# A change to a kernel

A Trainium2 kernel in raw Bass. Each change is traced through the code before it is run; then its result is given, and at the end why.

## The inputs

From the reference program:

~~~python
D_MODEL = 1024
BATCH = 1
SEQ = 512
DEPTH = 1
N_META = 16
BLOCK = 128
PAD = BLOCK - N_META
HEAD_DIM = 64
N_HEADS_A = 8
N_KV_A = 2
GROUP_A = N_HEADS_A // N_KV_A
WINDOW = 128
N_HEADS_B = 8
T5_BUCKETS = 32
T5_MAX_DIST = 128
PEER_HEADS = 8
PEER_NKEYS = 128
PEER_EXPERTS = PEER_NKEYS * PEER_NKEYS
PEER_DQ = 256
PEER_TOPK = 16
PEER_CHUNK = 128
LN_EPS = 1e-5
NEG = -1e30
DEEPNORM_ALPHA = (2 * DEPTH) ** 0.25
DEEPNORM_BETA = (8 * DEPTH) ** -0.25
FORGET_BIAS = 3.0
W_QA = N_HEADS_A * HEAD_DIM
W_KA = N_KV_A * HEAD_DIM
W_B = N_HEADS_B * HEAD_DIM
IN_SIZES = (W_QA, W_KA, W_KA, W_B, W_B, W_B, N_HEADS_B, D_MODEL, D_MODEL)
IN_VALUE_COLS = (False, False, True, False, False, True, False, False, False)
IN_COLS = W_QA + 2 * W_KA + 3 * W_B + N_HEADS_B + 2 * D_MODEL
kernel_name = 'hybrid_swa_fox_peer_block'
_drawn_inputs = setup_inputs
def setup_inputs(seed: int = 0) -> dict:
    key = jax.random.key(seed)
    ks = jax.random.split(key, 24)
    f32 = jnp.float32
    D = D_MODEL
    beta = DEEPNORM_BETA
    nrm = lambda k, shape, s: jax.random.normal(k, shape, f32) * s
    x = nrm(ks[0], (BATCH, SEQ, D), 1.0)
    meta_tokens = nrm(ks[1], (N_META, D), 1.0)
    emb_ln_g = 1.0 + nrm(ks[2], (D,), 0.02)
    emb_ln_b = nrm(ks[3], (D,), 0.02)
    rel_bias = nrm(ks[4], (T5_BUCKETS, N_HEADS_A), 0.5)
    in_keys = jax.random.split(ks[5], len(IN_SIZES))
    w_in = jnp.concatenate(
        [nrm(kk, (DEPTH, D, n), D ** -0.5 * (beta if isv else 1.0))
         for kk, n, isv in zip(in_keys, IN_SIZES, IN_VALUE_COLS)], axis=-1)
    b_in = nrm(ks[6], (DEPTH, IN_COLS), 0.02)
    f0 = W_QA + 2 * W_KA + 3 * W_B
    b_in = b_in.at[:, f0:f0 + N_HEADS_B].add(FORGET_BIAS)
    attn_sinks = nrm(ks[7], (DEPTH, N_HEADS_A), 0.5)
    w_pa = nrm(ks[8], (DEPTH, W_QA, D), W_QA ** -0.5 * beta)
    w_pb = nrm(ks[9], (DEPTH, W_B, D), W_B ** -0.5 * beta)
    w_o = nrm(ks[10], (DEPTH, D, D), D ** -0.5 * beta)
    ln1_g = 1.0 + nrm(ks[11], (DEPTH, D), 0.02)
    ln1_b = nrm(ks[12], (DEPTH, D), 0.02)
    peer_wq = nrm(ks[13], (DEPTH, D, PEER_HEADS * PEER_DQ), D ** -0.5)
    peer_subkeys = nrm(ks[14], (DEPTH, PEER_HEADS, 2, PEER_NKEYS, PEER_DQ // 2), (PEER_DQ // 2) ** -0.5)
    peer_u = nrm(ks[15], (DEPTH, PEER_EXPERTS, D), D ** -0.5 * beta)
    peer_v = nrm(ks[16], (DEPTH, PEER_EXPERTS, D), beta)
    ln2_g = 1.0 + nrm(ks[17], (DEPTH, D), 0.02)
    ln2_b = nrm(ks[18], (DEPTH, D), 0.02)
    return {'x': x, 'meta_tokens': meta_tokens, 'emb_ln_g': emb_ln_g, 'emb_ln_b': emb_ln_b,
            'rel_bias': rel_bias, 'w_in': w_in, 'b_in': b_in, 'attn_sinks': attn_sinks,
            'w_pa': w_pa, 'w_pb': w_pb, 'w_o': w_o, 'ln1_g': ln1_g, 'ln1_b': ln1_b,
            'peer_wq': peer_wq, 'peer_subkeys': peer_subkeys, 'peer_u': peer_u, 'peer_v': peer_v,
            'ln2_g': ln2_g, 'ln2_b': ln2_b}
def setup_inputs(seed=0):
    import zlib
    import numpy as np
    out = dict(_drawn_inputs(seed))
    spreads = {}
    factors = {'meta_tokens': 21.143,
     'rel_bias': 3.852,
     'attn_sinks': 64.0,
     'ln2_g': 8.243,
     'ln2_b': 8.334}
    for name, (base, spread) in spreads.items():
        noise = np.random.default_rng([zlib.crc32(name.encode()), seed]).standard_normal(out[name].shape)
        drawn = base * np.exp(spread * noise) if base else spread * noise
        out[name] = __import__('jax').numpy.asarray(drawn.astype(out[name].dtype))
    for name, factor in factors.items():
        out[name] = (out[name] * factor).astype(out[name].dtype)
    return out
~~~

## The kernel

This version passes the check below. Parts that the changes do not touch are left out, as marked.

~~~python
from contextlib import ExitStack
import numpy as np
import concourse.bass as bass
from concourse import mybir
P = 128
D = 1024
SEQ = 512
META = 16
COLS = SEQ + META
HALF = COLS // 2
KT = D // P
NBLK = SEQ // P
HEADS = 8
HD = 64
NKEYS = 128
TOPK = 16
BUCKETS = 32
EPS = 1e-5
ALPHA = 2.0 ** 0.25
NEG = -1e30
LOWEST = -3.0e38
GATE_SCALE = 2.0 ** 15
RING = 4
N_PROJ = 19
N_MERGE = 24
N_OUT = 8
N_PQ = 16
FIRST_MERGE = N_PROJ
N_GATE = 2 * (KT - 1)
UNIT_TILES = 2
FIRST_MIX = FIRST_MERGE + N_GATE
FIRST_OUT = FIRST_MERGE + N_MERGE
FIRST_PQ = FIRST_OUT + N_OUT
FIRST_U = FIRST_PQ + N_PQ
FIRST_V = FIRST_U + NKEYS
UNITS = 2 * NBLK * HEADS
DENSE = SEQ - P
LAST = FIRST_V + NKEYS
CHUNK = 8
BATCHES = (NBLK - 1) * P // CHUNK
STORED = 32
STORES = DENSE // STORED
VGROUP = 8
GATHERS = 8
SLOTS = HEADS * TOPK
UNIT_FIRST = ([FIRST_PQ + 4 + 2 * h for h in range(HEADS)] + [FIRST_U + 8 + 2 * h + h // 4 for h in range(HEADS)] +
              [FIRST_U + 30 + 4 * h for h in range(HEADS)] + [FIRST_U + 66 + 7 * h // 2 for h in range(HEADS)])
UNIT_SECOND = [n + (1 if k < 2 * HEADS else 2) for k, n in enumerate(UNIT_FIRST)]
DECODE = [4, 25, 61, 93]
TURN = [None, 29, 65, 99]
BATCH_AT = [31 + 2 * b for b in range(16)] + [67 + 2 * b for b in range(16)] + [100 + b for b in range(16)]
DOT, AXPY = 0, 1
ITEMS = ([(DOT, j) for j in range(SLOTS // 2)] +
         [it for j in range(SLOTS // 2) for it in ((DOT, SLOTS // 2 + j), (AXPY, j))] +
         [(AXPY, SLOTS // 2 + j) for j in range(SLOTS // 2)])
DOTS_DONE = [max(i + 1 for i, it in enumerate(ITEMS) if it == (DOT, j)) for j in range(SLOTS)]
COEF = 32
def items_per_step():
# ... lines 59 to 75 left out
    for s in range(9, 2 * NKEYS - 4):
        room += 0.98 * tensor[s] - vector[s]
        most = 2 if s < NKEYS else len(ITEMS)
        while room > 0 and counts[s] < most and sum(counts) < len(ITEMS):
            counts[s] += 1
            room -= 1.22 if sum(counts) <= 3 * SLOTS // 4 else 1.29
        room = min(room, 1.2)
    last = 2 * NKEYS - 5
    while sum(counts) < len(ITEMS):
        counts[last] += 1
        last -= 1
    return counts
AHEAD = 3
ITEMS_AT = [0]
# ... lines 90 to 95 left out
ALU = mybir.AluOpType
ACT = mybir.ActivationFunctionType
AX = mybir.AxisListType
C_ID, C_MASK, C_IOTA, C_IOTA16, C_EPS, C_ONE = 0, 128, 256, 384, 400, 401
C_COLS = 402
class Chain:
    def __init__(self, eng, sem):
        self.eng, self.sem, self.n, self.past = eng, sem, 0, 0
    def mark(self, ins):
        ins.then_inc(self.sem, 1)
        self.n += 1
    def settle(self):
        self.eng.wait_ge(self.sem, self.n + self.past)
    def settle_apart(self, memset, spare):
        self.settle()
        memset(spare, 0.0)
    def link(self, ins):
        self.mark(ins)
        self.settle()
    def loop(self, i, each):
        self.start, self.each, self.past = self.n, each, i * each
    def end(self, times):
        assert self.n - self.start == self.each, (self.n - self.start, self.each)
        self.n = self.start + self.each * times
        self.past = 0
def unit_of(u):
    window = u < UNITS // 2
    n, h = (u % (UNITS // 2)) // HEADS, u % HEADS
    tile, half = (h % 4, h // 4) if window else (h // 2, h % 2)
    return window, n, h, tile, half
def pieces_of(u):
    window, n, _, _, _ = unit_of(u)
    if window:
        return [(0, META, None), (META, P, 0)] if n == 0 else [(0, P, n - 1), (P, P, n)]
    return [(0, META, None)] + [(META + P * b, P, b) for b in range(n + 1)]
def width_of(u):
    c, k, _ = pieces_of(u)[-1]
    return c + k
PAIRED = UNITS // 2
STEPS = [(u, u + 1) for u in range(0, PAIRED, 2)] + [(u,) for u in range(PAIRED, UNITS)]
N_STEPS = len(STEPS)
def placed(s):
    return [(u, i * width_of(u)) for i, u in enumerate(STEPS[s])]
def pieces_at(s):
    return [(u, first + c, keys, b) for u, first in placed(s) for c, keys, b in pieces_of(u)]
def has_meta(s):
    return sum(b is None for _, _, _, b in pieces_at(s))
def tiles_before(s):
    return min(KT * N_GATE, UNIT_TILES * sum(len(x) for x in STEPS[:s]))
def slab_ended(s):
    done, before = tiles_before(s + 1) // KT, tiles_before(s) // KT
    return done - 1 if 0 <= s < N_STEPS and done > before else None
def block_ended(s):
    return STEPS[s][-1] // HEADS if 0 <= s < N_STEPS and STEPS[s][-1] % HEADS == HEADS - 1 else None
def build(nc, x, meta, consts, buckets, outside, norm_cols, b_cols, rel_bias, sinks, w_proj, w_merge, w_out,
          w_pq, subkeys, u_exp, v_exp, u_rows, norm_rows, out):
    ctx = ExitStack()
    with ctx:
        def sem(name):
            return ctx.enter_context(nc.semaphore(name))
        def place(stack, **specs):
            return [stack.enter_context(nc.sbuf_tensor(n, s, t)) for n, (s, t) in specs.items()]
        cst, ncol, bcol = place(ctx, cst=([P, C_COLS], F32), ncol=([P, 4 * KT], F32), bcol=([P, N_PROJ + 16], F32))
        raw, hi, lo = place(ctx, raw=([P, RING, D], F32), hi=([P, RING, D], F32R), lo=([P, RING, D], F32R))
        with ExitStack() as s:
            tok, gain_shift = place(s, tok=([P, NBLK, D], F32), gain_shift=([P, 2, D], F32))
        hT_hi, hT_lo = place(ctx, hT_hi=([P, KT, COLS], F32R), hT_lo=([P, KT, COLS], F32R))
        ident = cst[:, C_ID:C_ID + P]
        mask = cst[:, C_MASK:C_MASK + P]
        mean_of, = place(ctx, mean_of=([P, P], F32R))
        iota16 = cst[:, C_IOTA16:C_IOTA16 + TOPK]
        eps = cst[:, C_EPS:C_EPS + 1]
        one = cst[:, C_ONE:C_ONE + 1]
        spare, = place(ctx, spare=([P, 1], F32))
        with ExitStack() as s:
            biasA, qaT = place(s, biasA=([P, HEADS, 2 * P], F32), qaT=([P, 4, SEQ], F32))
        with ExitStack() as s:
            late_gates, = place(s, late_gates=([P, N_GATE // 2, SEQ], F32))
        acc, = place(ctx, acc=([P, KT, SEQ], F32))
        with ExitStack() as s:
# ... lines 176 to 179 left out
        with ExitStack() as s:
            oT_hi, oT_lo = place(s, oT_hi=([P, 2, 4, SEQ], F32R), oT_lo=([P, 2, 4, SEQ], F32R))
            with ExitStack() as t:
# ... lines 183 to 188 left out
                with ExitStack() as v:
                    relb, buck, wrow = place(v, relb=([BUCKETS, HEADS], F32), buck=([BUCKETS, 3 * P], F32),
                                             wrow=([HEADS, 2, 3 * P], F32))
                early_gates, = place(t, early_gates=([P, N_GATE // 2, SEQ], F32))
            gate, mix = place(s, gate=([P, 2, 2, SEQ], F32), mix=([P, 2, 2, SEQ], F32))
            m_hi, m_lo = place(s, m_hi=([P, KT, SEQ], F32R), m_lo=([P, KT, SEQ], F32R))
# ... lines 195 to 231 left out
        psS = ctx.enter_context(nc.psum_tensor("psS", [P, 2, 2 * SEQ], F32))
        psT = ctx.enter_context(nc.psum_tensor("psT", [P, 2 * SEQ], F32))
        psO = ctx.enter_context(nc.psum_tensor("psO", [P, 2, SEQ], F32))
        banks = [psS[:, 0, 0:SEQ], psS[:, 0, SEQ:], psS[:, 1, 0:SEQ], psS[:, 1, SEQ:],
                 psT[:, 0:SEQ], psT[:, SEQ:], psO[:, 0, :], psO[:, 1, :]]
        def out_bank(m):
            return (m + 4) % KT
        wide = [psS[:, 0, :], psS[:, 1, :], psT[:, :], psO[:, :, :].rearrange("p o q -> p (o q)")]
        w_dram = nc.dram_tensor("w_dram", [P, HEADS, 3 * P], F32).ap()
        c_dram = nc.dram_tensor("c_dram", [HEADS, COLS], F32).ap()
        sc_dram = nc.dram_tensor("sc_dram", [NBLK, P, 2 * HEADS * NKEYS], F32).ap()
        gelu_dram = nc.dram_tensor("gelu_dram", [NKEYS, P, DENSE], F32).ap()
        gates_dram = nc.dram_tensor("gates_dram", [STORES, P, NKEYS, STORED], F32).ap()
# ... lines 245 to 255 left out
        s_mm, nmax_done, exp_done, p_done, p_turned, pT_done, pM_done = (
            sem("s_mm"), sem("nmax_done"), sem("exp_done"), sem("p_done"), sem("p_turned"), sem("pT_done"), sem("pM_done"))
        pv_mm, o_hi_done, o_lo_done = sem("pv_mm"), sem("o_hi_done"), sem("o_lo_done")
        gate_in_done = sem("gate_in_done")
# ... lines 260 to 281 left out
        act_step, dve_step = sem("act_step"), sem("dve_step")
        block = ctx.enter_context(nc.Block())
        def slab_source(n):
            if n < FIRST_MERGE:
                return w_proj[n]
            if n < FIRST_OUT:
                return w_merge[n - FIRST_MERGE]
            if n < FIRST_PQ:
                return w_out[n - FIRST_OUT]
            if n < FIRST_U:
                return w_pq[n - FIRST_PQ]
            if n < FIRST_V:
                return u_exp[n - FIRST_U]
            return v_exp[n - FIRST_V]
        def load(sp, n):
            if n >= RING:
                sp.wait_ge(lo_done, n - RING + 1)
            sp.dma_start(raw[:, n % RING, :], slab_source(n)).then_inc(landed[n % RING], 16)
        def split_hi(act, n):
            act.wait_ge(landed[n % RING], 16 * (n // RING + 1))
            if n >= RING:
                act.wait_ge(slab_used, n - RING + 1)
            nc.scalar.activation(hi[:, n % RING, :], raw[:, n % RING, :], ACT.Copy).then_inc(hi_done, 1)
        def split_lo(dve, n):
            dve.wait_ge(hi_done, n + 1)
            nc.vector.tensor_tensor(lo[:, n % RING, :], raw[:, n % RING, :], hi[:, n % RING, :].bitcast(F32),
                                    ALU.subtract).then_inc(lo_done, 1)
        def split_product(out_ap, w_h, w_l, x_h, x_l, start, stop):
            nc.tensor.matmul(out_ap, w_h, x_l, start=start, stop=False)
            nc.tensor.matmul(out_ap, w_l, x_h, start=False, stop=False)
            return nc.tensor.matmul(out_ap, w_h, x_h, start=False, stop=stop)
        def slab_parts(slot, k):
            return hi[:, slot, k * P:(k + 1) * P], lo[:, slot, k * P:(k + 1) * P]
        def gate_input(v):
            half = N_GATE // 2
            return early_gates[:, v, :] if v < half else late_gates[:, v - half, :]
        def exp_count(s):
            return sum(2 if unit_of(u)[0] else 1 for step in STEPS[:s + 1] for u in step)
        def meta_count(s):
            return sum(has_meta(t) > 0 for t in range(s + 1))
        @block.sync
        def _(sp):
# ... lines 324 to 327 left out
            sp.dma_start(ncol[:, :], norm_cols).then_inc(cst_in, 16)
            sp.dma_start(bcol[:, :], b_cols).then_inc(cst_in, 16)
            for n in range(RING):
                load(sp, n)
# ... lines 332 to 400 left out
        def _(act):
            own = Chain(act, act_step)
            act.wait_ge(norm_done, 1)
            nc.scalar.activation(rs[:, 0, :], mv[:, :, 1], ACT.Sqrt, bias=eps).then_inc(std_done, 1)
            for n in range(AHEAD):
                split_hi(act, n)
            for k in range(KT):
                act.wait_ge(turned, k + 1)
                if k >= 2:
                    act.wait_ge(hT_lo_done, k - 1)
                nc.scalar.activation(xT[:, k % 2, :], psS[:, k % 2, 0:COLS], ACT.Identity, scale=ncol[:, k:k + 1],
                                     bias=ncol[:, KT + k:KT + k + 1]).then_inc(xT_done, 1)
                act.wait_ge(xT_done, k + 1)
                nc.scalar.activation(hT_hi[:, k, :], xT[:, k % 2, :], ACT.Copy).then_inc(hT_hi_done, 1)
            for n in range(N_PROJ):
                split_hi(act, n + AHEAD)
                if n == 1:
                    act.wait_ge(z_done, 1)
                    own.link(nc.scalar.activation(logf[:, 1, :], logf[:, 0, :], ACT.Abs))
                    own.link(nc.scalar.activation(logf[:, 2, :], logf[:, 1, :], ACT.Exp, scale=-1.0))
                    nc.scalar.activation(logf[:, 3, :], logf[:, 2, :], ACT.Ln, bias=one[0:HEADS, :]).then_inc(soft_done, 1)
            for b in range(NBLK + 1):
                act.wait_ge(v_turned, b + 1)
                if b < NBLK:
                    nc.scalar.activation(vN[:, b, :], psS[:, b % 2, 0:640], ACT.Copy).then_inc(v_ready, 1)
                else:
                    nc.scalar.activation(vM[:, :], psT[0:META, 0:640], ACT.Copy).then_inc(v_ready, 1)
            for s in range(N_STEPS + 4):
                if s < N_STEPS:
                    act.wait_ge(nmax_done, s + 1)
                    if s >= 2:
                        act.wait_ge(p_turned, s - 1)
                    for u, first in placed(s):
                        window, n, h, tile, half = unit_of(u)
                        if window:
                            nc.scalar.activation(sexp[:, u:u + 1], snk[:, 0, h:h + 1], ACT.Exp,
                                                 bias=nmax[:, u:u + 1]).then_inc(exp_done, 1)
                        cols = slice(first, first + width_of(u))
                        nc.scalar.activation(pexp[:, s % 2, cols], psS[:, s % 2, cols], ACT.Exp,
                                             bias=nmax[:, u:u + 1], accum_out=rsum[:, 0, u:u + 1]).then_inc(exp_done, 1)
                v = slab_ended(s - 1)
                if v is not None:
                    act.wait_ge(slab_used, FIRST_MERGE + v + 1)
                    tile = N_PROJ + 8 * (v % 2) + v // 2
                    nc.scalar.activation(gate_input(v), psS[:, v % 2, SEQ:], ACT.Identity,
                                         bias=bcol[:, tile:tile + 1]).then_inc(gate_in_done, 1)
                if 1 <= s <= N_STEPS:
                    act.wait_ge(p_turned, s)
                    if s >= 3:
                        act.wait_ge(pv_mm, s - 2)
                    cols = P * sum(b is not None for _, _, _, b in pieces_at(s - 1))
                    nc.scalar.activation(pT[:, (s - 1) % 2, 0:cols], psT[:, 0:cols], ACT.Copy).then_inc(pT_done, 1)
                    if has_meta(s - 1):
                        cols = P * has_meta(s - 1)
                        nc.scalar.activation(pM[:, (s - 1) % 2, :, :].rearrange("p g q -> p (g q)")[:, 0:cols],
                                             psT[0:META, SEQ:SEQ + cols], ACT.Copy).then_inc(pM_done, 1)
                v = slab_ended(s)
                if v is not None:
                    split_hi(act, FIRST_MERGE + v + AHEAD)
                w = block_ended(s - 3)
                if w is not None:
                    act.wait_ge(pv_mm, s - 2)
                    nc.scalar.activation(oT_hi[:, w // NBLK, :, (w % NBLK) * P:(w % NBLK + 1) * P],
                                         psO[:, w % 2, :].rearrange("p (t q) -> p t q", t=4),
                                         ACT.Copy).then_inc(o_hi_done, 1)
            for m in range(KT):
                if m >= 2:
                    act.wait_ge(mix_done, m - 1)
                if m < KT - 1:
                    split_hi(act, FIRST_MIX + m + AHEAD)
                    for j in range(2):
                        nc.scalar.activation(gate[:, m % 2, j, :], gate_input(2 * m + j), ACT.Sigmoid).then_inc(gate_done, 1)
                else:
                    for j in range(3):
                        n = FIRST_MIX + m + j
                        split_hi(act, n + AHEAD)
                        if j < 2:
                            act.wait_ge(slab_used, n + 1)
                            nc.scalar.activation(gate[:, m % 2, j, :], psS[:, m % 2, j * SEQ:(j + 1) * SEQ], ACT.Sigmoid,
                                                 bias=bcol[:, N_PROJ + 8 * j + m:N_PROJ + 8 * j + m + 1]).then_inc(gate_done, 1)
                act.wait_ge(mix_done, m + 1)
                nc.scalar.activation(m_hi[:, m, :], mix[:, m % 2, 0, :], ACT.Copy).then_inc(m_hi_done, 1)
# ... lines 483 to 496 left out
            act.wait_ge(var_mm, KT)
            nc.scalar.activation(nw[:, 0, :], banks[5], ACT.Sqrt, bias=eps).then_inc(sd_done, 1)
            for k in range(KT):
                act.wait_ge(gained, k + 1)
                nc.scalar.activation(acc[:, k, :], acc[:, k, :], ACT.Identity,
                                     bias=ncol[:, 3 * KT + k:3 * KT + k + 1]).then_inc(h_done, 1)
                act.wait_ge(h_done, k + 1)
                nc.scalar.activation(hT_hi[:, k, 0:SEQ], acc[:, k, :], ACT.Copy).then_inc(hT_hi_done, 1)
            act.wait_ge(keys_in, 16)
            nc.scalar.activation(sk_hi[:, :, :], sk_raw[:, :, :], ACT.Copy).then_inc(sk_hi_done, 1)
            for q in range(N_PQ + 1):
                if q < N_PQ:
# ... lines 509 to 511 left out
                    if q >= 2:
                        act.wait_ge(sc_mm, q - 1)
                    nc.scalar.activation(pq_hi[:, q % 2, :], psS[:, q % 2, 0:SEQ], ACT.Copy).then_inc(pq_hi_done, 1)
                if q >= 1:
                    act.wait_ge(sc_mm, q)
# ... lines 517 to 519 left out
            def gate_exp(t):
                act.wait_ge(less_done, t + 1)
                nc.scalar.activation(best[:, :], best[:, :], ACT.Exp).then_inc(g_exp_done, 1)
            def rows_of_first_block():
                act.wait_ge(row_turned, 1)
                nc.scalar.activation(h_row[:, :], wide[2], ACT.Copy)
                nc.scalar.activation(y_row[:, :], wide[2], ACT.Copy, scale=ALPHA).then_inc(row_done, 1)
            def evacuate_batch(b):
                act.wait_ge(G_mm, b + 1)
                chunk, part = b // (STORED // CHUNK), b % (STORED // CHUNK)
                if part == 0 and chunk >= 2:
                    act.wait_ge(gates_out[chunk % 2], 16 * (chunk // 2))
                nc.scalar.activation(gates[:, chunk % 2, :, part * CHUNK:(part + 1) * CHUNK],
                                     wide[2 + b % 2].rearrange("p (c b) -> p b c", c=CHUNK), ACT.Copy,
                                     scale=1.0 / GATE_SCALE).then_inc(G_act, 1)
            def store_chunk(q):
                act.wait_ge(G_act, (q + 1) * (STORED // CHUNK))
                act.dma_start(gates_dram[q], gates[:, q % 2, :, :]).then_inc(gates_out[q % 2], 16)
            def gelu_of_dots(c):
                act.wait_ge(item_done, DOTS_DONE[COEF * (c + 1) - 1])
                cols = slice(COEF * c, COEF * (c + 1))
                nc.scalar.activation(coef[:, cols], dots[:, cols], ACT.Gelu).then_inc(coef_done, 1)
            def norm_of_row_std(cols):
                nc.scalar.activation(rs2[:, 0, cols], mv2[:, cols, 1], ACT.Sqrt, bias=eps).then_inc(std2_done, 1)
            split_hi(act, FIRST_U + AHEAD)
            evacuated_batches = stored_chunks = gelu_chunks = 0
# ... lines 546 to 584 left out
        def _(dve):
            own = Chain(dve, dve_step)
            V = nc.vector
            def newton(y, var, t1):
                own.link(V.tensor_tensor(t1, y, y, ALU.mult))
                own.link(V.scalar_tensor_tensor(t1, var, EPS, t1, ALU.add, ALU.mult))
                own.link(V.tensor_scalar(t1, t1, -0.5, 1.5, ALU.mult, ALU.add))
                own.link(V.tensor_tensor(y, y, t1, ALU.mult))
# ... lines 593 to 623 left out
            for n in range(N_PROJ):
                split_lo(dve, n + AHEAD)
                dve.wait_ge(slab_used, n + 1)
                bias = bcol[:, n:n + 1]
                def halves(v):
                    return v.rearrange("p (b c) -> p b c", b=2)
                ps = halves(psS[:, n % 2, :])[:, :, 0:HALF]
                if n == 0:
                    V.tensor_scalar(halves(logf[:, 0, :]), ps[0:HEADS], bias[0:HEADS, :], None, ALU.add).then_inc(z_done, 1)
                    dve.wait_ge(z_done, 1)
                    V.tensor_scalar(logf[:, 4, :], logf[:, 0, :], 0.0, None, ALU.min).then_inc(evacuated, 1)
                    continue
                if 1 <= n <= 4 or 7 <= n <= 10:
                    dst = (qaT[:, n - 1, :] if n <= 4 else qbT[:, n - 7, :])
                    V.tensor_scalar(dst, psS[:, n % 2, 0:SEQ], bias, HD ** -0.5, ALU.add, ALU.mult).then_inc(evacuated, 1)
                else:
                    dst = kaT[:, :] if n == 5 else vT[:, 0, :] if n == 6 else (
                        kbT[:, n - 11, :] if n <= 14 else vT[:, n - 14, :])
                    if n == 5 or 11 <= n <= 14:
                        V.tensor_scalar(dst[:, 0:META], ps[:, 1, HALF - META:], bias, None, ALU.add)
                        V.tensor_scalar(dst[:, META:META + HALF], ps[:, 0, :], bias, None, ALU.add)
                        V.tensor_scalar(dst[:, META + HALF:], ps[:, 1, 0:HALF - META], bias, None,
                                        ALU.add).then_inc(evacuated, 1)
                    else:
                        V.tensor_scalar(halves(dst), ps, bias, None, ALU.add).then_inc(evacuated, 1)
                if n == 3:
                    dve.wait_ge(soft_done, 1)
# ... lines 651 to 661 left out
            for s in range(N_STEPS + 4):
                last_step = 1 <= s <= N_STEPS
                if last_step:
                    u0, u1 = STEPS[s - 1][0], STEPS[s - 1][-1] + 1
                def sum_done():
                    if last_step:
                        dve.wait_ge(exp_done, exp_count(s - 1))
                        if unit_of(u0)[0]:
                            r0 = rsum[:, 0, u0:u1]
                            own.mark(V.tensor_tensor(r0, r0, sexp[:, u0:u1], ALU.add))
                def invert_sum():
                    if last_step:
                        own.mark(V.reciprocal(rsum[:, 1, u0:u1], rsum[:, 0, u0:u1]))
                if s < N_STEPS:
                    u, count = STEPS[s][0], len(STEPS[s])
                    window, n, h, tile, half = unit_of(u)
                    L = width_of(u)
                    S = psS[:, s % 2, 0:count * L].rearrange("p (g k) -> p g k", g=count)
                    dve.wait_ge(s_mm, s + 1)
                    if window:
                        own.mark(V.tensor_tensor(S, S, biasA[:, h:h + count, 2 * P - L:2 * P], ALU.add))
                        sum_done()
                        own.settle()
                        own.mark(V.tensor_reduce(nmax[:, u:u + count], S, AX.X, ALU.max, negate=True))
                        invert_sum()
                        own.settle()
                        V.tensor_tensor(nmax[:, u:u + count], nmax[:, u:u + count], snk[:, 1, h:h + count],
                                        ALU.min).then_inc(nmax_done, 1)
                    else:
                        for g in range(count):
                            own.mark(V.scalar_tensor_tensor(S[:, g], S[:, g], cq[:, n, h + g:h + g + 1],
                                                            ckB[:, h + g, 0:L], ALU.add, ALU.subtract))
                        sum_done()
                        own.settle()
                        own.mark(V.tensor_tensor(S[:, :, L - P:L], S[:, :, L - P:L],
                                                 mask.unsqueeze(1).to_broadcast([P, count, P]), ALU.add))
                        invert_sum()
                        own.settle()
                        V.tensor_reduce(nmax[:, u:u + count], S, AX.X, ALU.max, negate=True).then_inc(nmax_done, 1)
                else:
                    sum_done()
                    own.settle()
                    invert_sum()
                    own.settle()
                if last_step:
                    for v, first in placed(s - 1):
                        probs = pexp[:, (s - 1) % 2, first:first + width_of(v)]
                        ins = V.tensor_scalar(probs, probs, rsum[:, 1, v:v + 1], None, ALU.mult)
                    ins.then_inc(p_done, 1)
                v = slab_ended(s)
                if v is not None:
                    split_lo(dve, FIRST_MERGE + v + AHEAD)
                w = block_ended(s - 3)
                if w is not None:
                    dve.wait_ge(o_hi_done, w + 1)
                    cols = slice((w % NBLK) * P, (w % NBLK + 1) * P)
                    V.tensor_tensor(oT_lo[:, w // NBLK, :, cols], psO[:, w % 2, :].rearrange("p (t q) -> p t q", t=4),
                                    oT_hi[:, w // NBLK, :, cols].bitcast(F32), ALU.subtract).then_inc(o_lo_done, 1)
            for m in range(KT):
                last = FIRST_MIX + m if m < KT - 1 else FIRST_OUT - 1
                for n in range(FIRST_MIX + m, last + 1):
                    split_lo(dve, n + AHEAD)
                dve.wait_ge(slab_used, last + 1)
                dve.wait_ge(gate_done, 2 * m + 2)
                if m >= 2:
                    dve.wait_ge(m_hi_done, m - 1)
                for j in range(2):
                    own.mark(V.tensor_tensor(mix[:, m % 2, j, :], banks[4 + 2 * (m % 2) + j], gate[:, m % 2, j, :], ALU.mult))
                own.settle()
                V.tensor_tensor(mix[:, m % 2, 0, :], mix[:, m % 2, 0, :], mix[:, m % 2, 1, :], ALU.add).then_inc(mix_done, 1)
                dve.wait_ge(m_hi_done, m + 1)
                V.tensor_tensor(m_lo[:, m, :], mix[:, m % 2, 0, :], m_hi[:, m, :].bitcast(F32),
                                ALU.subtract).then_inc(m_lo_done, 1)
            for m in range(KT):
                split_lo(dve, FIRST_OUT + m + AHEAD)
                own.link(V.tensor_tensor(acc[:, m, :], hT_hi[:, m, 0:SEQ].bitcast(F32), hT_lo[:, m, 0:SEQ].bitcast(F32),
                                         ALU.add))
                dve.wait_ge(slab_used, FIRST_OUT + m + 1)
                V.scalar_tensor_tensor(acc[:, m, :], acc[:, m, :], ALPHA, psS[:, m % 2, 0:SEQ],
                                       ALU.mult, ALU.add).then_inc(r_done, 1)
                dve.wait_ge(r_hi_done, m + 1)
# ... lines 743 to 759 left out
            for k in range(KT + 1):
# ... lines 761 to 763 left out
                if k >= 1:
                    dve.wait_ge(hT_hi_done, KT + k)
                    V.tensor_tensor(hT_lo[:, k - 1, 0:SEQ], acc[:, k - 1, :], hT_hi[:, k - 1, 0:SEQ].bitcast(F32),
                                    ALU.subtract).then_inc(hT_lo_done, 1)
            dve.wait_ge(sk_hi_done, 1)
            V.tensor_tensor(sk_lo[:, :, :], sk_raw[:, :, :], sk_hi[:, :, :].bitcast(F32), ALU.subtract).then_inc(sk_done, 1)
            def top_first(k):
                t, h, r = k // HEADS, k % HEADS, k % 2
                cols = slice(h * TOPK, (h + 1) * TOPK)
                first, second = slice(h * TOPK, h * TOPK + 8), slice(h * TOPK + 8, (h + 1) * TOPK)
                dve.wait_ge(now_in[r], 16 * (k // 2 + 1))
                own.settle_apart(V.memset, spare[:, :])
# ... lines 776 to 795 left out
            def top_second(k):
                t, h = k // HEADS, k % HEADS
                first, second = slice(h * TOPK, h * TOPK + 8), slice(h * TOPK + 8, (h + 1) * TOPK)
                if h == 0 and t >= 2:
                    dve.wait_ge(idx_turned, t - 1)
# ... lines 801 to 809 left out
            def heads_of(v):
                return v.rearrange("p (u k) -> p u k", k=TOPK)
            def decode_start(t):
                own.settle()
                own.mark(V.tensor_single_scalar(pos[:, 0, :], flat[:, :], 4, ALU.logical_shift_right))
                own.mark(V.tensor_single_scalar(pos[:, 1, :], flat[:, :], TOPK - 1, ALU.bitwise_and))
                own.mark(V.tensor_copy(toph[:, :, :, :], topi[:, :, :].unsqueeze(3).to_broadcast([P, 2, SLOTS, 2])))
                own.mark(V.tensor_reduce(gsum[:, 2, :], heads_of(best[:, :]), AX.X, ALU.max))
                own.settle()
                V.tensor_tensor(heads_of(best[:, :]), heads_of(best[:, :]),
                                gsum[:, 2, :].unsqueeze(2).to_broadcast([P, HEADS, TOPK]),
                                ALU.subtract).then_inc(less_done, 1)
                own.mark(V.tensor_copy(posh[:, :, :], pos[:, :, :]))
# ... lines 823 to 852 left out
            def turned_keys(t):
                dve.wait_ge(idx_turned, t)
                own.mark(V.tensor_copy(iaT[:, :], banks[4][:, 0:P]))
                own.mark(V.tensor_copy(ibT[:, :], banks[4][:, P:2 * P]))
                dve.wait_ge(gT_hi_done, t)
                own.mark(V.scalar_tensor_tensor(gT_lo[:, :], banks[5][:, 0:P], GATE_SCALE, gT_hi[:, :],
                                                ALU.mult, ALU.subtract))
                own.settle()
# ... lines 861 to 866 left out
                def spread(v):
                    return v[:, first:first + CHUNK].rearrange("p (q c) -> p q c", c=2).unsqueeze(2).to_broadcast(whole)
# ... lines 869 to 874 left out
            def weights_of_dots(c):
                dve.wait_ge(coef_done, c + 1)
                cols = slice(COEF * c, COEF * (c + 1))
                own.mark(V.tensor_tensor(coef[:, cols], coef[:, cols], g_row[:, cols], ALU.mult))
# ... lines 879 to 893 left out
            def at_position(n):
                for k in range(NBLK * HEADS):
                    if UNIT_FIRST[k] == n:
                        top_first(k)
                    if UNIT_SECOND[k] == n:
                        top_second(k)
# ... lines 900 to 912 left out
            for s in range(2 * NKEYS):
# ... lines 914 to 951 left out
                for i in range(ITEMS_AT[s], ITEMS_AT[s + 1]):
                    item(i)
            def row_stats(t, source):
                for c in range(2):
                    own.mark(V.bn_stats(stats2[:, t, 6 * c:6 * c + 6], source[:, c * 512:(c + 1) * 512]))
                own.settle()
                own.mark(V.bn_aggr(mv2[:, t, :], stats2[:, t, :]))
            def row_var(cols):
                own.settle()
                V.tensor_copy(rs2[:, 1, cols], mv2[:, cols, 1]).then_inc(var2_done, 1)
            def row_gain(t, source):
                own.mark(V.scalar_tensor_tensor(tok[:, t, :], source, mv2[:, t, 0:1], gain_shift[:, 0, :],
                                                ALU.subtract, ALU.mult))
            def row_rs(cols, count):
                dve.wait_ge(var2_done, count)
                dve.wait_ge(std2_done, count)
                own.link(V.reciprocal(rs2[:, 3, cols], rs2[:, 0, cols]))
                newton(rs2[:, 3, cols], rs2[:, 1, cols], rs2[:, 2, cols])
            def row_shift(t):
                V.scalar_tensor_tensor(tok[:, t, :], tok[:, t, :], rs2[:, 3, t:t + 1], gain_shift[:, 1, :],
                                       ALU.mult, ALU.add).then_inc(tok_done, 1)
            dve.wait_ge(item_done, len(ITEMS))
            row_stats(0, y_row)
            row_var(slice(0, 1))
# ... lines 976 to 983 left out
            for t in range(1, NBLK):
                dve.wait_ge(out_turned, t)
                row_stats(t, wide[(t + 1) % NBLK])
            row_var(slice(1, NBLK))
            for t in range(1, NBLK):
                row_gain(t, wide[(t + 1) % NBLK])
            row_rs(slice(1, NBLK), 2)
            for t in range(1, NBLK):
                row_shift(t)
        @block.tensor
        def _(pe):
            mm, turn = nc.tensor.matmul, nc.tensor.transpose
            def slab(n, slot, out_ap, x_h, x_l, ks, ends=(True, True)):
                for a, (k, kx) in enumerate(ks):
                    wh, wl = slab_parts(slot, k)
                    last = split_product(out_ap, wh, wl, x_h(kx), x_l(kx), ends[0] and a == 0,
                                         ends[1] and a == len(ks) - 1)
                return last
            def tokens(k):
                return hT_hi[:, k, 0:SEQ]
            def tokens_lo(k):
                return hT_lo[:, k, 0:SEQ]
            all_k = [(k, k) for k in range(KT)]
            pe.wait_ge(cst_in, 48)
            pe.wait_ge(norm_done, NBLK + 2)
            for k in range(KT):
                if k >= 2:
                    pe.wait_ge(xT_done, k - 1)
                for t in range(NBLK):
                    turn(psS[:, k % 2, t * P:(t + 1) * P], xin[:, t, k * P:(k + 1) * P], ident)
                turn(psS[:, k % 2, SEQ:COLS], xin[0:META, NBLK, k * P:(k + 1) * P],
                     ident[0:META, 0:META]).then_inc(turned, 1)
            pe.wait_ge(bias_in, 64)
            mm(psO[0:HEADS, 0, 0:3 * P], relb[:, :], buck[:, :], start=True, stop=True).then_inc(w_mm, 1)
            pe.wait_ge(xT_done, KT)
            for n in range(N_PROJ):
# ... lines 1020 to 1022 left out
                if 1 <= n <= 4 or 7 <= n <= 10:
                    last = slab(n, n % RING, psS[:, n % 2, 0:SEQ], tokens, tokens_lo, all_k)
                else:
                    for b in range(2):
                        half = slice(b * HALF, (b + 1) * HALF)
                        if n == 0 and b == 0:
                            for k in range(KT):
                                pe.wait_ge(hT_lo_done, k + 1)
                                slab(n, 0, psS[:, 0, 0:HALF], lambda k: hT_hi[:, k, half], lambda k: hT_lo[:, k, half],
                                     [(k, k)], ends=(k == 0, k == KT - 1))
                            continue
                        last = slab(n, n % RING, psS[:, n % 2, b * SEQ:b * SEQ + HALF], lambda k: hT_hi[:, k, half],
                                    lambda k: hT_lo[:, k, half], all_k)
                last.then_inc(slab_used, 1)
                if n == 6:
# ... lines 1038 to 1043 left out
            for b in range(NBLK + 1):
                if 2 <= b < NBLK:
                    pe.wait_ge(v_ready, b - 1)
                for f in range(5):
                    if b < NBLK:
                        last = turn(psS[:, b % 2, f * P:(f + 1) * P], vT[:, f, b * P:(b + 1) * P], ident)
                    else:
                        last = turn(psT[0:META, f * P:(f + 1) * P], vT[:, f, SEQ:COLS], ident)
                last.then_inc(v_turned, 1)
            pe.wait_ge(v_ready, NBLK + 1)
            def key_runs(u):
                runs = []
                for c, width, b in pieces_of(u):
                    k = 0 if b is None else META + b * P
                    if runs and runs[-1][2] == k:
                        runs[-1] = (*runs[-1][:2], k + width)
                    else:
                        runs.append((c, k, k + width))
                c, k0, k1 = runs[-1]
                if c + k1 - k0 > SEQ:
                    runs[-1:] = [(c, k0, k0 + SEQ - c), (SEQ, k0 + SEQ - c, k1)]
                return runs
            for s in range(-1, N_STEPS + 2):
                r = s + 1
                if r < N_STEPS:
                    if r >= 2:
                        pe.wait_ge(exp_done, exp_count(r - 2))
                    for u, first in placed(r):
                        window, n, h, tile, half = unit_of(u)
                        rows = slice(HD * half, HD * half + HD)
                        if width_of(u) > SEQ:
                            pe.wait_ge(gate_in_done, N_GATE - 1 + r % 2)
                        q = (qaT if window else qbT)[rows, tile, n * P:(n + 1) * P]
                        for c, k0, k1 in key_runs(u):
                            k = kaT[rows, k0:k1] if window else kbT[rows, tile, k0:k1]
                            last = mm(psS[:, r % 2, first + c:first + c + k1 - k0], q, k, start=True, stop=True)
                    last.then_inc(s_mm, 1)
                for done in range(tiles_before(max(s, 0)), tiles_before(s + 1)):
                    v, k = done // KT, done % KT
                    if k == 0:
                        pe.wait_ge(lo_done, FIRST_MERGE + v + 1)
                        if v >= 2:
                            pe.wait_ge(gate_in_done, v - 1)
                    last = slab(FIRST_MERGE + v, (FIRST_MERGE + v) % RING, psS[:, v % 2, SEQ:], tokens, tokens_lo,
                                [(k, k)], ends=(k == 0, k == KT - 1))
                    if k == KT - 1:
                        last.then_inc(slab_used, 1)
                if 1 <= s <= N_STEPS:
                    pe.wait_ge(p_done, s)
                    if s >= 2:
                        pe.wait_ge(pT_done, s - 1)
                        pe.wait_ge(pM_done, max(1, meta_count(s - 2)))
                    at = at_meta = 0
                    for _, c, width, b in pieces_at(s - 1):
                        src = pexp[:, (s - 1) % 2, c:c + width]
                        if b is None:
                            last = turn(psT[0:META, SEQ + at_meta:SEQ + at_meta + P], src, ident)
                            at_meta += P
                        else:
                            last = turn(psT[:, at:at + P], src, ident)
                            at += P
                    last.then_inc(p_turned, 1)
                if s >= 2:
                    pe.wait_ge(pT_done, s - 1)
                    pe.wait_ge(pM_done, max(1, meta_count(s - 2)))
                    at = at_meta = 0
                    for u in STEPS[s - 2]:
                        window, n, h, tile, half = unit_of(u)
                        w = u // HEADS
                        if w >= 2 and h == 0:
                            pe.wait_ge(o_hi_done, w - 1)
                            pe.wait_ge(o_lo_done, w - 1)
                        f = half * HD if window else P + h * HD
                        dst = psO[HD * half:HD * half + HD, w % 2, tile * P:(tile + 1) * P]
                        pieces = pieces_of(u)
                        for a, (_, _, b) in enumerate(pieces):
                            ends = dict(start=a == 0, stop=a == len(pieces) - 1)
                            if b is None:
                                last = mm(dst, vM[:, f:f + HD], pM[:, s % 2, at_meta, :], **ends)
                                at_meta += 1
                            else:
                                last = mm(dst, vN[:, b, f:f + HD], pT[:, s % 2, at:at + P], **ends)
                                at += P
                    last.then_inc(pv_mm, 1)
            pe.wait_ge(o_lo_done, 2 * NBLK)
            for m in range(KT):
                for j in (range(3) if m == KT - 1 else (2,)):
                    n = FIRST_MIX + m + (j if m == KT - 1 else 0)
                    pe.wait_ge(lo_done, n + 1)
                    if j < 2:
                        last = slab(n, n % RING, psS[:, m % 2, j * SEQ:(j + 1) * SEQ], tokens, tokens_lo, all_k)
                    else:
                        if m >= 2:
                            pe.wait_ge(mix_done, m - 1)
                        for e in range(2):
                            last = slab(n, n % RING, banks[4 + 2 * (m % 2) + e], lambda k: oT_hi[:, e, k, :],
                                        lambda k: oT_lo[:, e, k, :], [(4 * e + k, k) for k in range(4)])
                    last.then_inc(slab_used, 1)
            pe.wait_ge(mean_set, 1)
            def feature_mean(k):
                pe.wait_ge(r_lo_done, k + 1)
                mm(banks[4], mean_of[:, :], r_lo[:, k % 2, :], start=k == 0, stop=False)
                mm(banks[4], mean_of[:, :], r_hi[:, k % 2, :], start=False, stop=k == KT - 1).then_inc(mean_mm, 1)
            pe.wait_ge(gate_done, 2 * KT)
            for m in range(N_OUT):
                n = FIRST_OUT + m
                pe.wait_ge(lo_done, n + 1)
                pe.wait_ge(m_lo_done, KT)
                if m >= 2:
                    pe.wait_ge(r_done, m - 1)
                slab(n, n % RING, psS[:, m % 2, 0:SEQ], lambda k: m_hi[:, k, :], lambda k: m_lo[:, k, :],
                     all_k).then_inc(slab_used, 1)
                if m >= 1:
                    feature_mean(m - 1)
            feature_mean(KT - 1)
            for k in range(KT):
                pe.wait_ge(sq_lo_done, k + 1)
                mm(banks[5], mean_of[:, :], sq_lo[:, k % 2, :], start=k == 0, stop=False)
                mm(banks[5], mean_of[:, :], sq_hi[:, k % 2, :], start=False, stop=k == KT - 1).then_inc(var_mm, 1)
            for q in range(N_PQ + 1):
                if q < N_PQ:
# ... lines 1165 to 1168 left out
                    if q == 0:
                        for k in range(KT):
                            pe.wait_ge(hT_lo_done, KT + k + 1)
                            last = slab(n, n % RING, psS[:, 0, 0:SEQ], tokens, tokens_lo, [(k, k)], ends=(k == 0, k == KT - 1))
                        last.then_inc(slab_used, 1)
                    else:
                        slab(n, n % RING, psS[:, q % 2, 0:SEQ], tokens, tokens_lo, all_k).then_inc(slab_used, 1)
                if q >= 1:
                    c = q - 1
# ... lines 1178 to 1181 left out
                    for t in range(NBLK):
                        toks = slice(t * P, (t + 1) * P)
                        last = split_product(banks[4 + c % 4][:, toks], pq_hi[:, c % 2, toks], pq_lo[:, c % 2, toks],
                                             sk_hi[:, c, :], sk_lo[:, c, :], True, True)
                    last.then_inc(sc_mm, 1)
            def dense(k):
                return hT_hi[:, k, P:SEQ]
            def dense_lo(k):
                return hT_lo[:, k, P:SEQ]
            def gate_matrices(b):
                r = b % 2
                pe.wait_ge(hot_done, b + 1)
                if b >= 2:
                    pe.wait_ge(G_act, b - 1)
                for c in range(CHUNK):
                    dst = banks[4 + 2 * r + c // 4][:, (c % 4) * P:(c % 4 + 1) * P]
                    q, s = c // 2, c % 2
                    mm(dst, hotA[:, r, q, :, s], hotG_hi[:, r, q, :, s], start=True, stop=False)
                    last = mm(dst, hotA[:, r, q, :, s], hotG_lo[:, r, q, :, s], start=False, stop=True)
                last.then_inc(G_mm, 1)
            def turn_keys(t):
                pe.wait_ge(g_done, t)
                pe.wait_ge(row_done, 1)
                if t > 1:
                    pe.wait_ge(G_act, (t - 1) * (P // CHUNK))
                turn(banks[4][:, 0:P], keys[:, 0, :], ident)
                turn(banks[4][:, P:2 * P], keys[:, 1, :], ident)
                turn(banks[5][:, 0:P], best[:, :], ident).then_inc(idx_turned, 1)
            pe.wait_ge(sc_done, N_PQ)
            batch = 0
            for s in range(NKEYS):
                n = FIRST_U + s
                pe.wait_ge(lo_done, n + 1)
                if s >= RING:
                    pe.wait_ge(gelu_done, s - RING + 1)
                slab(n, n % RING, banks[s % RING][:, 0:DENSE], dense, dense_lo, all_k).then_inc(slab_used, 1)
                if s == 0:
                    for k in range(KT):
# ... lines 1220 to 1267 left out
def tiles(w):
    k, f = w.shape
    return w.reshape(k // P, P, f // P, P).transpose(2, 1, 0, 3)
def kernel(x, meta_tokens, emb_ln_g, emb_ln_b, rel_bias, w_in, b_in, attn_sinks, w_pa, w_pb, w_o,
# ... lines 1272 to 1287 left out
    both = np.stack([tiles(win[:, ga:ga + D]), tiles(win[:, gb:gb + D]),
                     np.concatenate([tiles(a["w_pa"][0].reshape(HEADS, HD, D)[order].reshape(512, D)),
                                     tiles(a["w_pb"][0])], axis=2)], axis=1)
    w_merge = np.concatenate([both[:-1, :2].reshape(N_GATE, P, D), both[:-1, 2].reshape(KT - 1, P, D),
                              both[-1].reshape(3, P, D)])
    bias = a["b_in"][0]
# ... lines 1294 to 1309 left out
    for name, v in ins.items():
        v = np.ascontiguousarray(v)
        arrays[f"in_{name}"] = v
        args.append(nc.dram_tensor(f"in_{name}", v.shape, mybir.dt.from_np(v.dtype), kind="ExternalInput").ap())
    out = nc.dram_tensor("out_0", (SEQ, D), F32, kind="ExternalOutput").ap()
# ... lines 1315 to 1318 left out
~~~

## The check

Each version is built for the chip and then run in the instruction-level simulator with its race detector on. The run must end, and the outputs must be finite and agree with the reference within bounds. A version can fail by a data race, a semaphore race, a deadlock, NaN or inf, wrong values, a read of memory that it has not written, or a refusal by the build. The simulator fills memory that was never written with NaN and refuses most reads of bytes that still belong to an earlier tile.

## Change 1, to the kernel above

~~~diff
--- before.py
+++ after.py
@@ -27,7 +27,6 @@
 N_PQ = 16
 FIRST_MERGE = N_PROJ
 N_GATE = 2 * (KT - 1)
-UNIT_TILES = 2
 FIRST_MIX = FIRST_MERGE + N_GATE
 FIRST_OUT = FIRST_MERGE + N_MERGE
 FIRST_PQ = FIRST_OUT + N_OUT
@@ -140,8 +139,10 @@
     return [(u, first + c, keys, b) for u, first in placed(s) for c, keys, b in pieces_of(u)]
 def has_meta(s):
     return sum(b is None for _, _, _, b in pieces_at(s))
+TILES = [2] * 32 + [4, 3, 4, 3, 4, 3, 3, 0] + [3, 3, 2, 3, 3, 2, 4, 4]
+WHOLE_GATES = 11
 def tiles_before(s):
-    return min(KT * N_GATE, UNIT_TILES * sum(len(x) for x in STEPS[:s]))
+    return sum(TILES[:s])
 def slab_ended(s):
     done, before = tiles_before(s + 1) // KT, tiles_before(s) // KT
     return done - 1 if 0 <= s < N_STEPS and done > before else None
@@ -442,8 +443,11 @@
                 if v is not None:
                     act.wait_ge(slab_used, FIRST_MERGE + v + 1)
                     tile = N_PROJ + 8 * (v % 2) + v // 2
-                    nc.scalar.activation(gate_input(v), psS[:, v % 2, SEQ:], ACT.Identity,
-                                         bias=bcol[:, tile:tile + 1]).then_inc(gate_in_done, 1)
+                    if v < WHOLE_GATES:
+                        dst, source = gate_input(v), psS[:, 1 - v % 2, SEQ:]
+                    else:
+                        dst, source = gate_input(v).rearrange("p (e t) -> p e t", e=2), psS[:, :, SEQ + SEQ // 2:]
+                    nc.scalar.activation(dst, source, ACT.Identity, bias=bcol[:, tile:tile + 1]).then_inc(gate_in_done, 1)
                 if 1 <= s <= N_STEPS:
                     act.wait_ge(p_turned, s)
                     if s >= 3:
@@ -708,7 +712,7 @@
                         probs = pexp[:, (s - 1) % 2, first:first + width_of(v)]
                         ins = V.tensor_scalar(probs, probs, rsum[:, 1, v:v + 1], None, ALU.mult)
                     ins.then_inc(p_done, 1)
-                v = slab_ended(s)
+                v = slab_ended(s - 1)
                 if v is not None:
                     split_lo(dve, FIRST_MERGE + v + AHEAD)
                 w = block_ended(s - 3)
@@ -1072,7 +1076,7 @@
                         window, n, h, tile, half = unit_of(u)
                         rows = slice(HD * half, HD * half + HD)
                         if width_of(u) > SEQ:
-                            pe.wait_ge(gate_in_done, N_GATE - 1 + r % 2)
+                            pe.wait_ge(gate_in_done, WHOLE_GATES - 1 + r % 2)
                         q = (qaT if window else qbT)[rows, tile, n * P:(n + 1) * P]
                         for c, k0, k1 in key_runs(u):
                             k = kaT[rows, k0:k1] if window else kbT[rows, tile, k0:k1]
@@ -1082,10 +1086,19 @@
                     v, k = done // KT, done % KT
                     if k == 0:
                         pe.wait_ge(lo_done, FIRST_MERGE + v + 1)
-                        if v >= 2:
+                        if v >= WHOLE_GATES:
+                            pe.wait_ge(gate_in_done, v)
+                        elif v >= 2:
                             pe.wait_ge(gate_in_done, v - 1)
-                    last = slab(FIRST_MERGE + v, (FIRST_MERGE + v) % RING, psS[:, v % 2, SEQ:], tokens, tokens_lo,
-                                [(k, k)], ends=(k == 0, k == KT - 1))
+                    n = FIRST_MERGE + v
+                    if v < WHOLE_GATES:
+                        last = slab(n, n % RING, psS[:, 1 - v % 2, SEQ:], tokens, tokens_lo, [(k, k)],
+                                    ends=(k == 0, k == KT - 1))
+                    else:
+                        for e in range(2):
+                            toks = slice(e * SEQ // 2, (e + 1) * SEQ // 2)
+                            last = slab(n, n % RING, psS[:, e, SEQ + SEQ // 2:], lambda k: hT_hi[:, k, toks],
+                                        lambda k: hT_lo[:, k, toks], [(k, k)], ends=(k == 0, k == KT - 1))
                     if k == KT - 1:
                         last.then_inc(slab_used, 1)
                 if 1 <= s <= N_STEPS:
@@ -1131,6 +1144,7 @@
                     n = FIRST_MIX + m + (j if m == KT - 1 else 0)
                     pe.wait_ge(lo_done, n + 1)
                     if j < 2:
+                        pe.wait_ge(gate_in_done, N_GATE)
                         last = slab(n, n % RING, psS[:, m % 2, j * SEQ:(j + 1) * SEQ], tokens, tokens_lo, all_k)
                     else:
                         if m >= 2:
~~~

### Trace

1. The hunks in order.
 - `UNIT_TILES` is removed.
 - `TILES` (a list per step) and `WHOLE_GATES = 11` are added; `tiles_before` becomes `sum(TILES[:s])`.
 - ScalarE gate evacuation: slabs v < 11 are read from `psS[:, 1 - v % 2, SEQ:]`, later ones from `psS[:, :, SEQ + SEQ // 2:]`, into `gate_input(v)`.
 - VectorE `split_lo` of the merge slabs moves from `slab_ended(s)` to `slab_ended(s - 1)`.
 - TensorE scores wider than 512 wait for `WHOLE_GATES - 1 + r % 2` on `gate_in_done`.
 - TensorE gate slabs: flipped parity for v < 11, two 256-column halves in both upper banks for v >= 11, with a wait for `gate_in_done >= v`.
 - The mix loop at m = 7 gains a wait for `gate_in_done >= N_GATE`.

2. The schedule. `UNITS` = 64, so `STEPS` has 16 pairs and 32 singles, and `N_STEPS` = 48. `TILES` has 32 + 8 + 8 = 48 entries summing to 64 + 24 + 24 = 112 = 8 * 14. Slabs 0 to 7 end at s = 3, 7, ..., 31. The running totals after s = 32 to 38 are 68, 71, 75, 78, 82, 85, 88, so slabs 8, 9 and 10 end at 34, 36 and 38. After s = 40 to 47 they are 91, 94, 96, 99, 102, 104, 108, 112, so slabs 11, 12 and 13 end at 42, 45 and 47. No step ends two slabs. A negative index, `slab_ended(-1)`, evaluates sums but is stopped by `0 <= s`. On TensorE, s = -1 gives an empty range through `max(s, 0)`. The counts close.

3. Can the later `split_lo` starve TensorE? Slab v needs `lo_done >= FIRST_MERGE + v + 1`, whose split follows the end of slab v - 3. For slab 11 that is slab 8, ended at 34, split by VectorE at 35, while slab 11 begins at 40. The last one, slab 13, ended at 47, is split at s = 48, inside the 52 iterations. The `hi_done` wait in `split_lo` still follows ScalarE's `slab_used` wait, so the ring slot is free. This closes.

4. Is there a cycle through `gate_in_done`? Slab 12 begins at s = 43 and waits for 12, the evacuation of slab 11. ScalarE does that in iteration 43, after `nmax_done >= 44`, which needs the scores of r = 43 from TensorE loop 42. Slab 13 begins at 46 and waits for 13, done in ScalarE iteration 46, needing scores from loop 45. Slab 11 at 40 waits for 11, done in iteration 39. All producers lie in earlier TensorE loops. The m = 7 wait for 14 follows ScalarE iteration 48, which needs `p_turned >= 48` only after the evacuation. No deadlock is visible.

5. Do the wide scores overwrite an unread whole slab? Steps 40 to 47 have n = 3 and width 16 + 4 * 128 = 528. For r = 40 (parity 0) the wait is 10, covering slab 9, the last odd one, in parity 0. For r = 41 (parity 1) it is 11, covering slab 10. Whole slabs are safe by that line.

6. Are the new operands legal? The destination `[P, 2, 256]` view matches the source `psS[:, :, 768:]`, two runs of 256 fp32. Each half matmul writes 256 columns within one bank. `hT_hi` and `hT_lo` tokens were read whole before. The lambdas over `toks` are called at once inside `slab`. This closes.

7. What else lives in the upper banks while slabs 11 to 13 run? `key_runs` merges the 528 keys into one run and splits it: `runs[-1:] = [(c, k0, k0 + SEQ - c), (SEQ, ...)]`. So each wide score writes columns 512 to 527 of `psS[:, r % 2]`, the same 2 KiB bank as the half at columns 768 to 1023. Bytes do not overlap: 512..527 against 768..1023. Banks do, on all 128 partitions.

8. Is VectorE's use of that bank ordered against the slab writes? At TensorE loop s = 39 the scores of r = 40 go out and `s_mm` becomes 41. VectorE step 40 takes `dve.wait_ge(s_mm, s + 1)` = 41 and then reads and writes `S`, `psS[:, 0, 0:528]`, so it touches columns 512 to 527 of the upper bank of parity 0. At loop s = 40 TensorE issues the scores of r = 41 (after `exp_count(39)`), then tiles 88, 89 and 90 of slab 11 into `psS[:, 0, 768:]` and `psS[:, 1, 768:]`.
 The waits before those tiles are `lo_done >= 31` and `gate_in_done >= 11`. The latter is ScalarE iteration 39, which waited for `nmax_done >= 40`, step 39's maximum, not step 40's. The first wait that covers step 40 is `p_done >= 40`, which sits after the tiles in the same loop; `exp_count(40)` comes only in loop 41. Nothing orders VectorE's add, mask and reduce of step 40, or ScalarE's `Exp` reading `psS[:, 0, 0:528]`, against these tile writes. The Trainium skill's PSUM page says two engines on one bank and quadrant at once raise `PSUM_COLLISION`, disjoint columns included. The suspicion stands.

9. Do later steps repeat it? At loop 41, tiles 91 to 93 write both upper banks while VectorE step 41 works on `psS[:, 1, 0:528]`. The same holds to loop 47. Before the change the wait for `N_GATE - 1 + r % 2` kept every gate slab out of a bank before a wide score entered it; that separation is gone.

10. Is the accumulation itself intact? Each score matmul carries `start=True`. At loop 41 the scores of r = 42 write columns 512 to 527 of `psS[:, 0]`, between tile 90 (k = 2) and tile 91 (k = 3). By the same PSUM page a `first_mm` clears the written-bits of the whole bank over the quadrants it writes, here all four. Tile 91 has `start=False`, finds clear bits at 768..1023 and overwrites, losing the contributions of k = 0 to 2 for tokens 0 to 255. Loop 42 (r = 43) does the same to parity 1 before tile 94, and slabs 12 and 13 suffer likewise. The order is TensorE's own program order, so this is certain and spoils the gate inputs of slabs 11 to 13 with finite numbers.

11. Weighing. Two faults follow from packing the late halves beside the score overflow. The unordered bank sharing is met first, in loop 40, and no semaphore on any schedule removes it; the lost partial sums begin in loop 41. If the detector goes by bytes alone, the columns are disjoint and the second fault would decide instead. Since the bank conflict arises earlier during the run, the forecast is a data race in the form of a PSUM bank conflict, with the lost partial sums as the close second.

Verdict before the run: it fails with a data race (chance of passing: 6 in 100).

### Result

The version failed with a data race.

~~~text
PsumBankConflict: PSUM bank conflict (core 0): PE WRITE(psS) and the earlier DVE WRITE(psS) both use PSUM bank 1, partitions 0-31, and nothing orders them: the earlier instruction is DVE instruction #344 and engine PE is only synchronized with DVE instructions through #342.
Prior Instruction I-5826 : DVE TensorScalarPtr wait:S[s_mm]>=41 out=[dt.float32@psS_set:[[2048, 128], [1, 528]]] in=[dt.float32@psS_set:[[2048, 128], [1, 528]], dt.float32@cq_set+24:[[32, 128], [1, 1]], dt.float32@ckB_set:[[4224, 128], [1, 528]]] op0=AluOpType.add reverse0=False op1=AluOpType.subtract reverse1=False apply_transpose=False is_tensor_scalar_addr=False is_scalar_tensor_tensor=True is_tensor_tensor_scan=False negate_second_output=False  update:S[dve_step]++1
Current Instruction I-11736 :  PE Matmult wait:S[gate_in_done]>=11 out=[dt.float32@psS_set+768:[[2048, 128], [1, 256]]] in=[dt.float32r@hT_lo_set:[[4224, 128], [1, 256]], dt.float32r@hi_set+2048:[[4096, 128], [1, 128]]] start_tensor_calc=True stop_tensor_calc=False tile_size=(128, 128) tile_position=(0, 0) 
~~~

## Trying a fix

Step 8 found this: PE's tile write at psS+768, after gate_in_done>=11, meets VectorE's step-40 add over 528 columns (s_mm>=41, DVE #344) in bank 1, while PE is synchronized only through #342. Step 10's cleared bits also require separate banks, so waits alone cannot suffice.

~~~diff
--- before.py
+++ after.py
@@ -140,5 +140,5 @@
 def has_meta(s):
     return sum(b is None for _, _, _, b in pieces_at(s))
-TILES = [2] * 32 + [4, 3, 4, 3, 4, 3, 3, 0] + [3, 3, 2, 3, 3, 2, 4, 4]
+TILES = [2] * 32 + [4, 3, 4, 3, 4, 3, 3, 0] + [4, 4, 0, 3, 3, 2, 4, 4]
 WHOLE_GATES = 11
 def tiles_before(s):
@@ -447,5 +447,5 @@
                         dst, source = gate_input(v), psS[:, 1 - v % 2, SEQ:]
                     else:
-                        dst, source = gate_input(v).rearrange("p (e t) -> p e t", e=2), psS[:, :, SEQ + SEQ // 2:]
+                        dst, source = gate_input(v), psO[:, int(v == WHOLE_GATES), :]
                     nc.scalar.activation(dst, source, ACT.Identity, bias=bcol[:, tile:tile + 1]).then_inc(gate_in_done, 1)
                 if 1 <= s <= N_STEPS:
@@ -1089,15 +1089,10 @@
                         if v >= WHOLE_GATES:
                             pe.wait_ge(gate_in_done, v)
+                            pe.wait_ge(o_lo_done, 6 if v == WHOLE_GATES else 7)
                         elif v >= 2:
                             pe.wait_ge(gate_in_done, v - 1)
                     n = FIRST_MERGE + v
-                    if v < WHOLE_GATES:
-                        last = slab(n, n % RING, psS[:, 1 - v % 2, SEQ:], tokens, tokens_lo, [(k, k)],
-                                    ends=(k == 0, k == KT - 1))
-                    else:
-                        for e in range(2):
-                            toks = slice(e * SEQ // 2, (e + 1) * SEQ // 2)
-                            last = slab(n, n % RING, psS[:, e, SEQ + SEQ // 2:], lambda k: hT_hi[:, k, toks],
-                                        lambda k: hT_lo[:, k, toks], [(k, k)], ends=(k == 0, k == KT - 1))
+                    dst = psS[:, 1 - v % 2, SEQ:] if v < WHOLE_GATES else psO[:, int(v == WHOLE_GATES), :]
+                    last = slab(n, n % RING, dst, tokens, tokens_lo, [(k, k)], ends=(k == 0, k == KT - 1))
                     if k == KT - 1:
                         last.then_inc(slab_used, 1)
@@ -1127,4 +1122,6 @@
                             pe.wait_ge(o_hi_done, w - 1)
                             pe.wait_ge(o_lo_done, w - 1)
+                            if w == 2 * NBLK - 1:
+                                pe.wait_ge(gate_in_done, WHOLE_GATES + 1)
                         f = half * HD if window else P + h * HD
                         dst = psO[HD * half:HD * half + HD, w % 2, tile * P:(tile + 1) * P]
@@ -1140,4 +1137,5 @@
                     last.then_inc(pv_mm, 1)
             pe.wait_ge(o_lo_done, 2 * NBLK)
+            pe.wait_ge(gate_in_done, N_GATE)
             for m in range(KT):
                 for j in (range(3) if m == KT - 1 else (2,)):
@@ -1145,5 +1143,4 @@
                     pe.wait_ge(lo_done, n + 1)
                     if j < 2:
-                        pe.wait_ge(gate_in_done, N_GATE)
                         last = slab(n, n % RING, psS[:, m % 2, j * SEQ:(j + 1) * SEQ], tokens, tokens_lo, all_k)
                     else:
~~~

Slab 11 uses psO bank 1 in loops 40 and 41, before block 7 enters it at loop 42; slabs 12 and 13 use psO bank 0 from loop 43, after block 6 leaves. Waits guard both handovers, and no score shares those banks. The tile total stays 112. A deadlock is the main risk, but each awaited copy needs only earlier TensorE loops. A fault in left-out lines could still appear. Chance of passing: 88 in 100.

The patched version passed the check.

The run confirms that the late slabs in `psO` clear the bank conflict and yield values within bounds; the patched version was not run on a chip. It is a cure: no wide score shares a bank with those slabs, so step 10's loss goes too. The try went too far in saying that the cleared bits require separate banks: a group that no `start=True` matmul enters keeps its sums in a shared bank, as slab 13 did in the failing version. Waits alone do not suffice, because the clearing follows TensorE's own program order. The two-halves layout and the tiles of loop 42 are given up. The moved wait for `N_GATE` was not tested alone. No other printed place needs mending.

## Why change 1 failed

Two engines' accesses to one PSUM bank and quadrant must be ordered, even at disjoint columns; the message and the PSUM page both say so. Before the change, waiting for `N_GATE - 1 + r % 2` let a wide score into an upper bank only after the last gate slab there had been evacuated.

The second fault has its own rule: a `start=True` matmul must not fall inside an open accumulation group in its bank and quadrants.

By that page a chip is harmed too where the two accesses coincide, with `PSUM_COLLISION` and mostly dropped VectorE writes; not run on a chip.

The trace in hindsight. Step 8 decided it, with the very pair, bank and waits that the message names.

Step 10 is false in "slabs 12 and 13 suffer likewise" and "spoils the gate inputs of slabs 11 to 13". Slab 13 takes tiles 104 to 111, in loops 46 and 47. The score of r = 47 is issued in loop 46 before tile 104, whose `start` opens the group, and loop 47 issues no score because r = 48. Only slabs 11 and 12 lose partial sums.

Step 3 is false in "The last one, slab 13, ended at 47, is split at s = 48". The end of slab 13 triggers the split of `FIRST_MERGE + 16` at s = 48; slab 13 itself is split at s = 39, after slab 10 ended at 38. Its conclusion stands.

Step 9's "The same holds to loop 47" is too wide for loops 43 and 46. There the wait on `gate_in_done` before the first tile covers VectorE's work of steps 43 and 46, and the unordered work is that of steps 44 and 47, whose scores were issued just before the tiles.

The second fault never showed in a run, since the check stopped earlier. The patched version lacks it: slabs 11 to 13 accumulate in `psO`, slab 11 is evacuated before block 7 enters its bank, and block 6 has left the other bank before slab 12 begins.

The doubt in step 11, whether the detector goes by bytes alone, is settled: it goes by bank.

To carry over. When PSUM work is moved into columns left free beside another operand, check whole banks in each 32-partition quadrant and not bytes: the other engines' accesses to the same bank and quadrant must be ordered with it, and a `start=True` matmul must not fall inside an open accumulation group there.
